# A change to a kernel

A Trainium2 kernel in Tile. Each change is traced through the code before it is run; then its result is given, and at the end why.

## The reference

~~~python
import numpy as np
def setup_inputs():
    B, S, D = 8, 8192, 512
    return {
        "x": np.random.randn(B, S, D).astype(np.float32),
        "lengths": np.random.randint(16, S, size=(B,)).astype(np.int64),
        "w": np.random.randn(D, D).astype(np.float32),
    }
def reference(x, lengths, w):
    B, S, D = x.shape
    pos = np.arange(S)[None, :, None]
    mask = (pos < lengths[:, None, None]).astype(np.float32)
    masked = x * mask
    cs = np.cumsum(masked, axis=1)
    midpoints = (lengths // 2).clip(0)
    b_idx = np.arange(B)
    mid_features = cs[b_idx, midpoints, :]
    return np.matmul(mid_features[:, None, :], w).squeeze(1).astype(np.float32)
import numpy as _np_drawn
_drawn = setup_inputs
def setup_inputs():
    _np_drawn.random.seed(118111574)
    return _drawn()
~~~

## The kernel

This version passes the check below.

~~~python
from contextlib import ExitStack, contextmanager
import concourse.bass as bass
import concourse.tile as tile
from concourse import mybir
from concourse._compat import with_exitstack
from concourse.ordered_engine_set import OrderedEngineSet
F32 = mybir.dt.float32
I32 = mybir.dt.int32
BF16 = mybir.dt.bfloat16
ALU = mybir.AluOpType
ds = bass.ds
P = 128
@with_exitstack
def kernel_body(
    ctx: ExitStack,
    tc: tile.TileContext,
    x: bass.AP,
    lengths: bass.AP,
    w: bass.AP,
    out: bass.AP,
):
    nc = tc.nc
    ctx.enter_context(nc.allow_non_contiguous_dma(reason="lengths"))
    B, S, D = x.shape
    G = 4
    BLK = P * G
    BLIND = 2
    NS = 3
    PER = 2 * NS
    ROUNDS = -(-(B * S // 2 // BLK - BLIND - 1) // PER)
    ITEMS = BLIND + ROUNDS * PER
    KC = D // P
    PARTS = [(256, 0, 2, 4), (128, 1, 4, 4), (64, 3, 4, 2)]
    CUTS = [0, 2, 3, 4]
    WT = G * B
    RR = -(-B // NS)
    xf = x.rearrange("b s d -> (b s) d")
    lens_words = lengths.tensor.reshape([B]).bitcast(I32).ap().rearrange("(o t) -> o t", o=1)
    ctx.enter_context(
        tc.tile_critical(sync_engine=mybir.EngineType.Pool, no_gpsimd_drain=True)
    )
    def sb(name, shape, dt=F32):
        return ctx.enter_context(nc.sbuf_tensor(name, shape, dt))
    def ps(name, shape):
        return ctx.enter_context(nc.psum_tensor(name, shape, F32))
    def sem(name):
        return tc.alloc_semaphore(name)
    first = sb("first", [P, BLIND, G, D])
    xt = sb("xt", [P, NS, 2, G, D])
    last = sb("last", [P, G, D])
    rem = sb("rem", [P, NS, G, D])
    wt = sb("wt", [P, KC, D])
    lens1 = sb("lens1", [1, 2 * NS * RR], I32)
    len_f = sb("len_f", [1, B])
    len_i = sb("len_i", [P, B], I32)
    ones = sb("ones", [1, P])
    zero = sb("zero", [1, P])
    idle = sb("idle", [P, P])
    tick = sb("tick", [P, 1], BF16)
    special = sb("special", [P, B])
    one8 = sb("one8", [P, B])
    cnt, blocks, has, usual, begin = [sb(n, [P, B + (n == "begin")], I32 if n in ("cnt", "blocks") else F32)
                                      for n in ("cnt", "blocks", "has", "usual", "begin")]
    K = S // 2 // BLK
    steps = sb("steps", [1, B, K], I32)
    above = sb("above", [1, B, K])
    usual1, begin1 = [sb(n + "1", [1, B + (n == "begin")]) for n in ("usual", "begin")]
    step_c = sb("step_c", [1, B - 1])
    step_a = sb("step_a", [1, B - 1])
    item = sb("item", [P, ITEMS], I32)
    item_a = sb("item_a", [1, ITEMS], I32)
    since = sb("since", [P, B + 1, ITEMS])
    part_a = sb("part_a", [1, ITEMS, B - 1])
    sum_a = sb("sum_a", [1, ITEMS])
    addr = sb("addr", [1, ITEMS], I32)
    row_last = sb("row_last", [1, 1], I32)
    cur_first = sb("cur_first", [P, BLIND, B])
    cur = sb("cur", [P, NS, 2, B])
    e_last = sb("e_last", [P, B])
    cap = sb("cap", [P, B, G], I32)
    pid = sb("pid", [P, 1], I32)
    m4 = sb("m4", [P, 1], I32)
    sh = sb("sh", [P, 1], I32)
    bits = sb("bits", [P, G], I32)
    thr_i = sb("thr_i", [P, 2], I32)
    thr = sb("thr", [P, G], I32)
    table = sb("table", [P, max(B * (WT + 1), NS * RR * WT)])
    cur_rem = sb("cur_rem", [P, NS, WT])
    fold_i = sb("fold_i", [P, B], I32)
    fold = sb("fold", [P, B])
    s_sb = sb("s_sb", [P, D])
    t_sb = sb("t_sb", [P, KC, 32])
    o_sb = [sb(f"o_sb{h}", [B, D // 2]) for h in range(2)]
    s_ps = ps("s_ps", [P, D])
    t_ps = ps("t_ps", [P, D])
    o_ps = ps("o_ps", [P, D])
    n_ps = ps("n_ps", [P, D])
    idle_ps = ps("idle_ps", [P, D])
    s_done, s_free, s_full = [[sem(f"{n}{k}") for k in range(NS)] for n in ("done", "free", "full")]
    s_rdone, s_rfree, s_rem = [[sem(f"{n}{q}") for q in range(NS)] for n in ("rdone", "rfree", "rem")]
    s_last = [sem(f"last{h}") for h in range(len(CUTS) - 1)]
    s_first = [sem(f"first{b}") for b in range(BLIND)]
    s_w, s_len1, s_out = sem("w"), sem("len1"), sem("out")
    s_pool, s_dve, s_pe, s_act = sem("pool"), sem("dve"), sem("pe"), sem("act")
    def take(eng, s, n):
        eng.wait_ge(s, n).then_inc(s, -n)
    def pairs(eng, n, body, k=0, most=NS):
        if k < most:
            with eng.If_cmp(n, 2 * k + 1, "IS_GE"):
                body(k)
                pairs(eng, n, body, k + 1, most)
    def rounds_of(eng, n, least):
        assert all((i + PER - 1) * 43 >> 8 == -(-i // PER) for i in range(ITEMS))
        to = eng.alloc_register(f"{eng.engine.name}_rounds")
        eng.reg_alu(to, n, PER - 1, ALU.add)
        eng.reg_alu(to, to, 43, ALU.mult)
        eng.reg_alu(to, to, 8, ALU.logical_shift_right)
        eng.reg_alu(to, to, least, ALU.max)
        return eng.snap(to, min_val=least, max_val=ROUNDS)
    def less(eng, n, by):
        eng.reg_alu(n, n, by, ALU.subtract)
        eng.reg_alu(n, n, 0, ALU.max)
    DVE_SEL, DVE_ADDR, DVE_N, DVE_FIRST, DVE_MASK, DVE_ALL = 2, 15, 6, 32, 49, 58
    DVE_LAST = DVE_ALL + 6
    PE_ALL, PE_SUM, PE_OUT = 2, 3, 4
    nc.sync.dma_start(out=lens1[:, :2 * B], in_=lens_words).then_inc(s_len1, 16)
    nc.scalar.dma_start(out=wt[:], in_=w.rearrange("(p kc) d -> p kc d", kc=KC)).then_inc(s_w, 16)
    for b in range(BLIND):
        nc.sync.dma_start(
            out=first[:, b], in_=xf[b * S:b * S + BLK].rearrange("(p g) d -> p g d", g=G)
        ).then_inc(s_first[b], 16)
    block = nc.Block(no_gpsimd_drain=True)
    block.__enter__()
    @contextmanager
    def ending(eng, name, hint):
        eng.br(name)
        with nc.body(name, valid_engines=OrderedEngineSet([eng.engine])):
            yield
            eng.br(f"{name}_end").branch_hint(hint)
        nc.switch_bb(f"{name}_end")
    def rows(eng, at, base, offset, count):
        eng.reg_alu(at, base, offset, ALU.add)
        return xf[ds(eng.snap(at), count)]
    @block.sync
    def _(sp):
        hint = sp.mark_branch_hint_location()
        off, left, apart = [sp.alloc_register(f"sp_{n}") for n in ("off", "left", "apart")]
        at = [sp.alloc_register(f"sp_at{i}") for i in range(2)]
        facts = [sp.alloc_register(f"sp_fact{i}") for i in range(2)]
        sp.reg_mov(off, BLIND + 2)
        def load(k):
            take(sp, s_free[k], 1)
            def block(h, n=1):
                to = xt[:, k].rearrange("p h g d -> p (h g) d")[:, h * G:(h + n) * G]
                sp.dma_start(
                    out=to, in_=xf[ds(sp.snap(at[h]), n * BLK)].rearrange("(p g) d -> p g d", g=n * G)
                ).then_inc(s_full[k], 16)
            sp.reg_alu(apart, at[1], at[0], ALU.subtract)
            with sp.If_cmp(left, 2 * k + 2, "IS_GE"):
                with sp.If_cmp(apart, BLK, "IS_EQ"):
                    block(0, 2)
                    sp.sem_inc(s_full[k], 16)
                with sp.Else():
                    block(0)
                    block(1)
            with sp.Else():
                block(0)
                sp.sem_inc(s_full[k], 16)
            if k == NS - 1:
                sp.wait_ge(s_dve, DVE_ALL)
            sp.load(at, addr[:, ds(sp.snap(off, min_val=BLIND + 2, max_val=ITEMS - 2), 2)])
            sp.reg_alu(off, off, 2, ALU.add)
            sp.reg_alu(off, off, ITEMS - 2, ALU.min)
        sp.wait_ge(s_dve, DVE_ADDR)
        sp.load([left] + at, addr[:, BLIND - 1:BLIND + 2])
        with sp.Fori(0, rounds_of(sp, left, 1)):
            pairs(sp, left, load)
            less(sp, left, PER)
        sp.wait_ge(s_dve, DVE_ALL)
        sp.load([facts[0]], addr[:, :1])
        sp.load([facts[1]], row_last[:])
        with sp.If_cmp(facts[0], 1, "IS_GE"):
            from_rows = xf[ds(sp.snap(facts[1]), BLK)].rearrange("(p g) d -> p g d", g=G)
            for h, (a, b) in enumerate(zip(CUTS, CUTS[1:])):
                sp.dma_start(out=last[:, a:b], in_=from_rows[:, a:b]).then_inc(s_last[h], 16)
        with ending(sp, "sp_last", hint):
            sp.wait_ge(s_dve, DVE_LAST)
            sp.dma_start(out=out[:, :D // 2], in_=o_sb[0][:]).then_inc(s_out, 16)
    @block.scalar
    def _(act):
        hint = act.mark_branch_hint_location()
        alu = act.reg_alu
        base, at, t = [act.alloc_register(f"act_{n}") for n in ("base", "at", "t")]
        words = [act.alloc_register(f"act_n{i}") for i in range(2 * NS)]
        pair, top = act.alloc_register("act_pair"), 2 * NS * (RR - 1)
        some = act.alloc_register("act_some")
        act.reg_mov(base, 0)
        act.reg_mov(pair, 0)
        act.reg_mov(some, B)
        act.memzero(lens1[:, 2 * B:])
        for q in range(NS):
            act.memzero(rem[:, q]).then_inc(s_rfree[q], 1)
        act.wait_ge(s_len1, 16)
        with act.Fori(0, RR):
            act.load(words, lens1[:, ds(act.snap(pair, min_val=0, max_val=top), 2 * NS)])
            def rest(q):
                n = words[2 * q]
                alu(t, n, 1, ALU.logical_shift_right)
                alu(t, t, 1, ALU.add)
                alu(n, t, n, ALU.min)
                take(act, s_rfree[q], 1)
                for count, start, step, g in PARTS:
                    alu(t, n, count, ALU.bitwise_and)
                    with act.If_cmp(t, 1, "IS_GE"):
                        alu(t, n, ~(2 * count - 1), ALU.bitwise_and)
                        act.dma_start(
                            out=rem[start::step, q, :g],
                            in_=rows(act, at, base, t, count).rearrange("(p g) d -> p g d", g=g),
                        ).then_inc(s_rem[q], 16)
                    with act.Else():
                        act.sem_inc(s_rem[q], 16)
                alu(at, n, ~63, ALU.bitwise_and)
                alu(at, at, base, ALU.add)
                alu(t, n, 63, ALU.bitwise_and)
                def load_last(count):
                    to = rem[3::4, q, 2:] if count > 32 else rem[3:4 * count:4, q, 2:3]
                    act.dma_start(
                        out=to,
                        in_=xf[ds(act.snap(at), count)].rearrange("(g p) d -> p g d", g=to.shape[1]),
                    ).then_inc(s_rem[q], 16)
                with act.If_cmp(t, 33, "IS_GE"):
                    load_last(64)
                with act.Else():
                    with act.If_cmp(t, 17, "IS_GE"):
                        load_last(32)
                    with act.Else():
                        with act.If_cmp(t, 1, "IS_GE"):
                            load_last(16)
                        with act.Else():
                            act.sem_inc(s_rem[q], 16)
                alu(base, base, S, ALU.add)
            for q in range(NS):
                if q < B - NS * (RR - 1):
                    rest(q)
                else:
                    with act.If_cmp(some, q + 1, "IS_GE"):
                        rest(q)
            less(act, some, NS)
            alu(pair, pair, 2 * NS, ALU.add)
            alu(pair, pair, top, ALU.min)
        with ending(act, "act_last", hint):
            act.wait_ge(s_pe, PE_OUT)
            for j in range(2):
                copy = act.copy(out=o_sb[1][:, j * P:(j + 1) * P], in_=o_ps[64 + 32 * j:64 + 32 * j + B, :P])
            copy.then_inc(s_act, 1)
            act.wait_ge(s_act, 1)
            act.dma_start(out=out[:, D // 2:], in_=o_sb[1][:]).then_inc(s_out, 16)
    @block.gpsimd
    def _(pool):
        for a, b, one in ((0, BLIND, 2), (BLIND, B - 1, 1), (B - 1, B, 2)):
            pool.iota(steps[:, a:b], pattern=[[0, b - a], [2 * BLK, K]], base=one * 2 * BLK - 2,
                      channel_multiplier=0)
        pool.iota(item[:], pattern=[[1, ITEMS]], base=0, channel_multiplier=0)
        pool.iota(item_a[:], pattern=[[BLK, ITEMS]], base=BLK - BLIND * BLK, channel_multiplier=0)
        pool.iota(pid[:], pattern=[[0, 1]], base=0, channel_multiplier=1)
        pool.iota(thr_i[:], pattern=[[P, 2]], base=0, channel_multiplier=1)
        pool.iota(fold_i[:], pattern=[[-1, B]], base=128, channel_multiplier=1).then_inc(s_pool, 1)
        for k in range(NS):
            pool.sem_inc(s_free[k], 1)
        pool.memset(tick[:], 1.0)
        pool.memset(idle[:], 1.0).then_inc(s_pool, 1)
    @block.vector
    def _(dve):
        done = 0
        hint = dve.mark_branch_hint_location()
        def step(do, *args, **kw):
            nonlocal done
            if done:
                dve.wait_ge(s_dve, done)
            do(*args, **kw).then_inc(s_dve, 1)
            done += 1
        def shape(ap, *to):
            return ap.to_broadcast(to)
        step(dve.memset, ones[:], 1.0)
        step(dve.memset, zero[:], 0.0)
        assert done == DVE_SEL
        step(dve.memset, one8[:], 1.0)
        step(dve.memset, step_c[:], float(S))
        step(dve.memset, step_c[:, BLIND - 1:BLIND], float(S - BLK))
        dve.wait_ge(s_len1, 16)
        step(dve.tensor_copy, out=len_f[:], in_=lens1[:, :2 * B:2])
        assert done == DVE_N, done
        def sinces(begin, a, b):
            parts = begin.shape[0]
            step(dve.tensor_tensor, out=since[:parts, 1:B, a:b],
                 in0=shape(item[:parts, a:b].unsqueeze(1), parts, B - 1, b - a),
                 in1=shape(begin[:, 1:B].unsqueeze(2), parts, B - 1, b - a), op=ALU.is_ge)
        def addresses(a, b):
            step(dve.tensor_tensor, out=part_a[:, a:b],
                 in0=since[:1, 1:B, a:b].rearrange("p b i -> p i b"),
                 in1=shape(step_a[:].unsqueeze(1), 1, b - a, B - 1), op=ALU.mult)
            step(dve.tensor_reduce, out=sum_a[:, a:b], in_=part_a[:, a:b], axis=mybir.AxisListType.X, op=ALU.add)
            step(dve.tensor_tensor, out=addr[:, a:b], in0=item_a[:, a:b], in1=sum_a[:, a:b], op=ALU.add)
        dve.wait_ge(s_pool, 1)
        step(dve.tensor_tensor, out=above[:], in0=shape(lens1[:, :2 * B:2].unsqueeze(2), 1, B, K), in1=steps[:],
             op=ALU.is_ge)
        step(dve.tensor_reduce, out=usual1[:], in_=above[:], axis=mybir.AxisListType.X, op=ALU.add)
        step(dve.tensor_tensor_scan, out=begin1[:, 1:], data0=one8[:1], data1=usual1[:],
             initial=float(BLIND), op0=ALU.mult, op1=ALU.add)
        step(dve.tensor_scalar, out=addr[:, 1:2], in0=begin1[:, B:], scalar1=float(-BLIND), scalar2=None, op0=ALU.add)
        step(dve.scalar_tensor_tensor, out=step_a[:], in0=usual1[:, :B - 1], scalar=float(-BLK), in1=step_c[:],
             op0=ALU.mult, op1=ALU.add)
        sinces(begin1, BLIND, BLIND + PER)
        addresses(BLIND, BLIND + PER)
        assert done == DVE_ADDR, done
        step(dve.memset, special[:], 0.0)
        step(dve.memset, special[:, :BLIND], 1.0)
        step(dve.memset, special[:, B - 1:], 1.0)
        step(dve.memset, since[:, :1], 1.0)
        step(dve.memset, since[:, B:], 0.0)
        step(dve.memset, cur_first[:], 0.0)
        step(dve.memset, bits[:], 256)
        step(dve.memset, thr[:], 0)
        step(dve.memset, table[:], 0.0)
        dve.wait_ge(s_pe, 1)
        step(dve.tensor_copy, out=len_i[:], in_=n_ps[:, :B])
        step(dve.tensor_scalar, out=cnt[:], in0=len_i[:], scalar1=1, scalar2=None, op0=ALU.logical_shift_right)
        step(dve.tensor_scalar, out=cnt[:], in0=cnt[:], scalar1=1, scalar2=None, op0=ALU.add)
        step(dve.tensor_tensor, out=cnt[:], in0=cnt[:], in1=len_i[:], op=ALU.min)
        step(dve.tensor_scalar, out=blocks[:], in0=cnt[:], scalar1=9, scalar2=None, op0=ALU.logical_shift_right)
        step(dve.scalar_tensor_tensor, out=has[:], in0=blocks[:], scalar=1.0, in1=special[:],
             op0=ALU.is_ge, op1=ALU.mult)
        step(dve.tensor_copy, out=cur_first[:].rearrange("p k b -> p (k b)")[:, ::B + 1], in_=has[:, :BLIND])
        step(dve.tensor_copy, out=addr[:, :1], in_=has[:1, B - 1:])
        assert done == DVE_FIRST, done
        step(dve.tensor_tensor, out=usual[:], in0=blocks[:], in1=has[:], op=ALU.subtract)
        step(dve.tensor_tensor_scan, out=begin[:, 1:], data0=one8[:], data1=usual[:],
             initial=float(BLIND), op0=ALU.mult, op1=ALU.add)
        sinces(begin, 0, ITEMS)
        step(dve.tensor_tensor, out=cur[:].rearrange("p k h b -> p b (k h)"), in0=since[:, :B, BLIND:BLIND + PER],
             in1=since[:, 1:, BLIND:BLIND + PER], op=ALU.subtract)
        step(dve.tensor_scalar, out=m4[:], in0=pid[:], scalar1=3, scalar2=None, op0=ALU.bitwise_and)
        step(dve.tensor_scalar, out=pid[:], in0=pid[:], scalar1=1, scalar2=None, op0=ALU.bitwise_and)
        step(dve.tensor_scalar, out=sh[:], in0=m4[:], scalar1=1, scalar2=None, op0=ALU.is_gt)
        step(dve.tensor_scalar, out=sh[:], in0=sh[:], scalar1=1, scalar2=None, op0=ALU.add)
        step(dve.tensor_tensor, out=sh[:], in0=sh[:], in1=pid[:], op=ALU.mult)
        step(dve.tensor_tensor, out=bits[:], in0=bits[:], in1=shape(sh[:], P, G),
             op=ALU.logical_shift_right)
        step(dve.tensor_scalar, out=m4[:], in0=m4[:], scalar1=3, scalar2=None, op0=ALU.is_equal)
        step(dve.tensor_tensor, out=bits[:, 2:], in0=bits[:, 2:], in1=shape(m4[:], P, 2),
             op=ALU.subtract)
        step(dve.tensor_scalar, out=thr_i[:], in0=thr_i[:], scalar1=2, scalar2=None,
             op0=ALU.logical_shift_right)
        step(dve.tensor_tensor, out=thr[:, 2:], in0=thr_i[:], in1=shape(m4[:], P, 2), op=ALU.mult)
        tab = table[:, :B * (WT + 1)].rearrange("p (b q) -> p b q", b=B)
        step(dve.tensor_tensor, out=cap[:], in0=shape(cnt[:].unsqueeze(2), P, B, G),
             in1=shape(bits[:].unsqueeze(1), P, B, G), op=ALU.bitwise_and)
        step(dve.tensor_tensor, out=tab[:, :, 0:G * B:B], in0=cap[:],
             in1=shape(thr[:].unsqueeze(1), P, B, G), op=ALU.is_gt)
        rests = table[:, :NS * RR * WT].rearrange("p (r q w) -> p r q w", q=NS, w=WT)
        step(dve.tensor_copy, out=cur_rem[:], in_=rests[:, 0])
        assert done == DVE_MASK, done
        addresses(BLIND + PER, ITEMS)
        step(dve.tensor_scalar, out=row_last[:], in0=blocks[:1, B - 1:], scalar1=BLK,
             scalar2=(B - 1) * S - BLK, op0=ALU.mult, op1=ALU.add)
        step(dve.memset, t_ps[:, :P], 0.0)
        step(dve.memset, e_last[:], 0.0)
        step(dve.memset, e_last[:, B - 1:], 1.0)
        step(dve.tensor_scalar, out=fold_i[:], in0=fold_i[:], scalar1=31, scalar2=None,
             op0=ALU.bitwise_and)
        step(dve.tensor_scalar, out=fold[:], in0=fold_i[:], scalar1=0, scalar2=None,
             op0=ALU.is_equal)
        assert done == DVE_ALL, done
        dve.wait_ge(s_dve, done)
        left, at, of, some = [dve.alloc_register(f"dve_{n}") for n in ("left", "at", "of", "some")]
        dve.load([left], addr[:, 1:2])
        dve.reg_mov(at, BLIND + PER)
        dve.reg_mov(of, 1)
        dve.reg_mov(some, B - NS)
        with dve.Fori(1, rounds_of(dve, left, RR)):
            less(dve, left, PER)
            def weights(k):
                take(dve, s_done[k], 1)
                here = ds(dve.snap(at, min_val=BLIND + PER, max_val=ITEMS - PER) + 2 * k, 2)
                dve.tensor_tensor(
                    out=cur[:, k], in0=since[:, :B, here].rearrange("p b h -> p h b"),
                    in1=since[:, 1:, here].rearrange("p b h -> p h b"), op=ALU.subtract,
                ).then_inc(s_free[k], 1)
            for k in range(NS):
                pairs(dve, left, weights, k, k + 1)
                with dve.If_cmp(some, k + 1, "IS_GE"):
                    take(dve, s_rdone[k], 1)
                    dve.tensor_copy(
                        out=cur_rem[:, k],
                        in_=rests[:, ds(dve.snap(of, min_val=1, max_val=RR - 1), 1), k].rearrange("p o w -> p (o w)"),
                    ).then_inc(s_rfree[k], 1)
            less(dve, some, NS)
            dve.reg_alu(at, at, PER, ALU.add)
            dve.reg_alu(at, at, ITEMS - PER, ALU.min)
            dve.reg_alu(of, of, 1, ALU.add)
            dve.reg_alu(of, of, RR - 1, ALU.min)
        dve.wait_ge(s_pe, PE_ALL)
        for h in range(2):
            step(dve.tensor_copy, out=s_sb[:, 2 * P * h:2 * P * (h + 1)], in_=s_ps[:, 2 * P * h:2 * P * (h + 1)])
        dve.wait_ge(s_pe, PE_SUM)
        for h in range(2):
            step(dve.transpose, out=t_sb[:, 2 * h:2 * h + 2].rearrange("p k c -> p (k c)"),
                 in_=t_ps[:, :P].rearrange("p (c k) -> p k c", k=KC)[:, 2 * h:2 * h + 2])
        with ending(dve, "dve_last", hint):
            dve.wait_ge(s_pe, PE_OUT)
            for j in range(2):
                step(dve.tensor_copy, out=o_sb[0][:, j * P:(j + 1) * P], in_=o_ps[32 * j:32 * j + B, :P])
        assert done == DVE_LAST, done
    @block.tensor
    def _(pe):
        def add(j, weights, rows):
            return pe.matmul(s_ps[32 * j:32 * j + B], lhsT=weights, rhs=rows,
                             start=False, stop=False, skip_group_check=True,
                             tile_position=(0, 32 * j))
        def add_column(j, weights, row):
            return pe.matmul(t_ps[32 * j:32 * j + B, :P], lhsT=weights, rhs=row[:, P * j:P * (j + 1)],
                             start=False, stop=False, skip_group_check=True,
                             tile_position=(0, 32 * j))
        def keep_busy(n=1):
            for _ in range(n):
                pe.matmul(idle_ps[:], lhsT=idle[:], rhs=idle[:, :1].to_broadcast((P, D)), start=True, stop=True)
        def tell():
            pe.matmul(idle_ps[:1, :1], lhsT=tick[:], rhs=tick[:], start=True,
                      stop=True).then_inc(s_pe, 1)
        pe.addr_align(256, offset=80, max_nops=0)
        hint = pe.mark_branch_hint_location()
        pe.wait_ge(s_dve, DVE_SEL)
        pe.matmul(s_ps[:], lhsT=zero[:], rhs=zero[:, :1].to_broadcast((1, D)), start=True,
                  stop=False, skip_group_check=True)
        pe.wait_ge(s_dve, DVE_N)
        pe.matmul(n_ps[:, :B], lhsT=ones[:], rhs=len_f[:], start=True, stop=True).then_inc(s_pe, 1)
        pe.wait_ge(s_pool, 2)
        keep_busy()
        left, some, has_last = [pe.alloc_register(f"pe_{n}") for n in ("left", "some", "has")]
        pe.wait_ge(s_dve, DVE_FIRST)
        pe.load([has_last, left], addr[:, :2])
        pe.reg_mov(some, B)
        rounds = rounds_of(pe, left, RR)
        for b in range(BLIND):
            keep_busy(b)
            pe.wait_ge(s_first[b], 16)
            for j in range(G):
                add(j, cur_first[:, b], first[:, b, j])
        BUSY = [3, 1, 0]
        pe.wait_ge(s_dve, DVE_MASK)
        with pe.Fori(0, rounds):
            def add_pair(k):
                keep_busy(BUSY[k])
                take(pe, s_full[k], 32)
                with pe.If_cmp(left, 2 * k + 2, "IS_GE"):
                    for j in range(G):
                        add(j, cur[:, k, 1], xt[:, k, 1, j])
                for j in range(G):
                    mm = add(j, cur[:, k, 0], xt[:, k, 0, j])
                mm.then_inc(s_done[k], 1)
            for k in range(NS):
                pairs(pe, left, add_pair, k, k + 1)
                with pe.If_cmp(some, k + 1, "IS_GE"):
                    take(pe, s_rem[k], 16 * (len(PARTS) + 1))
                    for j in range(G):
                        mm = add(j, cur_rem[:, k, j * B:(j + 1) * B], rem[:, k, j])
                    mm.then_inc(s_rdone[k], 1)
            less(pe, left, PER)
            less(pe, some, NS)
        tell()
        def add_last(h):
            pe.wait_ge(s_last[h], 16)
            for g in range(CUTS[h], CUTS[h + 1]):
                for j in range(4):
                    mm = add_column(j, e_last[:], last[:, g])
            return mm
        def fold_half(h):
            pe.wait_ge(s_dve, DVE_ALL + 1 + h)
            for j in range(2 * h, 2 * h + 2):
                mm = add_column(j, fold[:], s_sb)
            return mm
        with pe.If_cmp(has_last, 1, "IS_GE"):
            add_last(0)
            fold_half(0)
            add_last(1)
            fold_half(1)
            add_last(2).then_inc(s_pe, 1)
        with pe.Else():
            fold_half(0)
            fold_half(1).then_inc(s_pe, 1)
        with ending(pe, "product", hint):
            pe.wait_ge(s_w, 16)
            for kc in range(KC):
                if kc % 2 == 0:
                    pe.wait_ge(s_dve, DVE_ALL + 3 + kc // 2)
                for j in range(4):
                    mm = pe.matmul(o_ps[32 * j:32 * j + B, :P], lhsT=t_sb[:, kc, :B],
                                   rhs=wt[:, kc, j * P:(j + 1) * P],
                                   start=(kc == 0), stop=(kc == KC - 1), tile_position=(0, 32 * j))
            mm.then_inc(s_pe, 1)
    block.__exit__(None, None, None)
    nc.sync.wait_ge(s_out, 32)
_INS = ['x', 'lengths', 'w']
_OUTS = [((8, 512), 'float32')]
def kernel(**inputs):
    import numpy as _np
    import concourse.bacc as _bacc
    import concourse.tile as _tile
    from concourse import mybir as _mybir
    from concourse.bass_utils import run_bass_kernel_spmd as _run
    nc = _bacc.Bacc("TRN2", target_bir_lowering=False, num_devices=1)
    arrays, args = {}, []
    for name in _INS:
        a = _np.ascontiguousarray(inputs[name])
        if a.dtype.kind in "iu":
            a = a.astype(_np.int64)
        arrays[f"in_{name}_dram"] = a
        args.append(nc.dram_tensor(f"in_{name}_dram", a.shape, _mybir.dt.from_np(a.dtype), kind="ExternalInput").ap())
    for i, (shape, dtype) in enumerate(_OUTS):
        dt = _mybir.dt.from_np(_np.dtype(dtype))
        args.append(nc.dram_tensor(f"out_{i}_dram", shape, dt, kind="ExternalOutput").ap())
    with _tile.TileContext(nc) as tc:
        kernel_body(tc, *args)
    r = _run(nc, [arrays], core_ids=[0])
    got = tuple(r.results[0][f"out_{i}_dram"] for i in range(len(_OUTS)))
    return got[0]
~~~

## The check

Each version is built for the chip and then run in the instruction-level simulator with its race detector on. The run must end, and the outputs must be finite and agree with the reference within bounds. A version can fail by a data race, a semaphore race, a deadlock, NaN or inf, wrong values, a read of memory that it has not written, or a refusal by the build. The simulator fills memory that was never written with NaN and refuses most reads of bytes that still belong to an earlier tile. Tile gives a tile its slot at its first write; tiles of one tag take their slots in the order in which the code first writes them, while other ready work may be reordered; a deadlock over slots is found when the kernel is built. The race detector takes semaphore waits and drains, with what follows from them, as order. Queue order serves between TensorE's matmuls and transposes, except in the row-tile case below; on another engine it does not order a compute instruction's write after an earlier compute instruction's read, whatever the distance. It also counts as data races, when nothing orders them, two engines on one PSUM bank and 32-partition quadrant, reads included; two matmuls from different row tiles of one tiling mode into one bank and quadrant; and two Pool instructions in which different Q7 cores both read or both write the same 16 partitions, the cores being counted from each operand's start partition. A wait on an engine's compute instruction covers its earlier compute instructions. Most reads of SBUF or PSUM bytes last written under another tensor's name are refused, padding included.

## Change 1, to the kernel above

~~~diff
--- before.py
+++ after.py
@@ -31,7 +31,8 @@
     ITEMS = BLIND + ROUNDS * PER
     KC = D // P
     PARTS = [(256, 0, 2, 4), (128, 1, 4, 4), (64, 3, 4, 2)]
-    CUTS = [0, 2, 3, 4]
+    ENDS = [(slice(0, 2), slice(0, D)), (slice(2, 3), slice(0, D)),
+            (slice(3, 4), slice(0, D // 2)), (slice(3, 4), slice(D // 2, D))]
     WT = G * B
     RR = -(-B // NS)
     xf = x.rearrange("b s d -> (b s) d")
@@ -98,7 +99,7 @@
     idle_ps = ps("idle_ps", [P, D])
     s_done, s_free, s_full = [[sem(f"{n}{k}") for k in range(NS)] for n in ("done", "free", "full")]
     s_rdone, s_rfree, s_rem = [[sem(f"{n}{q}") for q in range(NS)] for n in ("rdone", "rfree", "rem")]
-    s_last = [sem(f"last{h}") for h in range(len(CUTS) - 1)]
+    s_last = [sem(f"last{h}") for h in range(len(ENDS))]
     s_first = [sem(f"first{b}") for b in range(BLIND)]
     s_w, s_len1, s_out = sem("w"), sem("len1"), sem("out")
     s_pool, s_dve, s_pe, s_act = sem("pool"), sem("dve"), sem("pe"), sem("act")
@@ -121,10 +122,13 @@
         eng.reg_alu(n, n, by, ALU.subtract)
         eng.reg_alu(n, n, 0, ALU.max)
     DVE_SEL, DVE_ADDR, DVE_N, DVE_FIRST, DVE_MASK, DVE_ALL = 2, 15, 6, 32, 49, 58
-    DVE_LAST = DVE_ALL + 6
-    PE_ALL, PE_SUM, PE_OUT = 2, 3, 4
+    DVE_LAST = DVE_ALL + 5
+    PE_ALL, PE_SUM, PE_OUT = 2, 3, 5
     nc.sync.dma_start(out=lens1[:, :2 * B], in_=lens_words).then_inc(s_len1, 16)
-    nc.scalar.dma_start(out=wt[:], in_=w.rearrange("(p kc) d -> p kc d", kc=KC)).then_inc(s_w, 16)
+    for h in range(2):
+        nc.scalar.dma_start(
+            out=wt[:, 2 * h:2 * h + 2], in_=w[D // 2 * h:D // 2 * (h + 1)].rearrange("(p k) d -> p k d", k=2)
+        ).then_inc(s_w, 16)
     for b in range(BLIND):
         nc.sync.dma_start(
             out=first[:, b], in_=xf[b * S:b * S + BLK].rearrange("(p g) d -> p g d", g=G)
@@ -181,8 +185,8 @@
         sp.load([facts[1]], row_last[:])
         with sp.If_cmp(facts[0], 1, "IS_GE"):
             from_rows = xf[ds(sp.snap(facts[1]), BLK)].rearrange("(p g) d -> p g d", g=G)
-            for h, (a, b) in enumerate(zip(CUTS, CUTS[1:])):
-                sp.dma_start(out=last[:, a:b], in_=from_rows[:, a:b]).then_inc(s_last[h], 16)
+            for h, (some, columns) in enumerate(ENDS):
+                sp.dma_start(out=last[:, some, columns], in_=from_rows[:, some, columns]).then_inc(s_last[h], 16)
         with ending(sp, "sp_last", hint):
             sp.wait_ge(s_dve, DVE_LAST)
             sp.dma_start(out=out[:, :D // 2], in_=o_sb[0][:]).then_inc(s_out, 16)
@@ -248,12 +252,14 @@
             less(act, some, NS)
             alu(pair, pair, 2 * NS, ALU.add)
             alu(pair, pair, top, ALU.min)
+        act.wait_ge(s_pe, PE_ALL)
+        act.copy(out=s_sb[:, D // 2:], in_=s_ps[:, D // 2:]).then_inc(s_act, 1)
         with ending(act, "act_last", hint):
             act.wait_ge(s_pe, PE_OUT)
             for j in range(2):
                 copy = act.copy(out=o_sb[1][:, j * P:(j + 1) * P], in_=o_ps[64 + 32 * j:64 + 32 * j + B, :P])
             copy.then_inc(s_act, 1)
-            act.wait_ge(s_act, 1)
+            act.wait_ge(s_act, 2)
             act.dma_start(out=out[:, D // 2:], in_=o_sb[1][:]).then_inc(s_out, 16)
     @block.gpsimd
     def _(pool):
@@ -400,12 +406,11 @@
             dve.reg_alu(of, of, 1, ALU.add)
             dve.reg_alu(of, of, RR - 1, ALU.min)
         dve.wait_ge(s_pe, PE_ALL)
+        step(dve.tensor_copy, out=s_sb[:, :D // 2], in_=s_ps[:, :D // 2])
         for h in range(2):
-            step(dve.tensor_copy, out=s_sb[:, 2 * P * h:2 * P * (h + 1)], in_=s_ps[:, 2 * P * h:2 * P * (h + 1)])
-        dve.wait_ge(s_pe, PE_SUM)
-        for h in range(2):
+            dve.wait_ge(s_pe, PE_SUM + h)
             step(dve.transpose, out=t_sb[:, 2 * h:2 * h + 2].rearrange("p k c -> p (k c)"),
-                 in_=t_ps[:, :P].rearrange("p (c k) -> p k c", k=KC)[:, 2 * h:2 * h + 2])
+                 in_=t_ps[:, P // 2 * h:P // 2 * (h + 1)].rearrange("p (c k) -> p k c", k=2))
         with ending(dve, "dve_last", hint):
             dve.wait_ge(s_pe, PE_OUT)
             for j in range(2):
@@ -417,10 +422,13 @@
             return pe.matmul(s_ps[32 * j:32 * j + B], lhsT=weights, rhs=rows,
                              start=False, stop=False, skip_group_check=True,
                              tile_position=(0, 32 * j))
-        def add_column(j, weights, row):
-            return pe.matmul(t_ps[32 * j:32 * j + B, :P], lhsT=weights, rhs=row[:, P * j:P * (j + 1)],
-                             start=False, stop=False, skip_group_check=True,
-                             tile_position=(0, 32 * j))
+        def add_columns(weights, row, halves=slice(0, 2)):
+            for j in range(4):
+                to = t_ps[32 * j:32 * j + B, :P].rearrange("b (h i) -> b h i", h=2)[:, halves]
+                of = row.rearrange("p (h j i) -> p h j i", j=4, i=P // 2)[:, :, j]
+                mm = pe.matmul(to, lhsT=weights, rhs=of, start=False, stop=False,
+                               skip_group_check=True, tile_position=(0, 32 * j))
+            return mm
         def keep_busy(n=1):
             for _ in range(n):
                 pe.matmul(idle_ps[:], lhsT=idle[:], rhs=idle[:, :1].to_broadcast((P, D)), start=True, stop=True)
@@ -468,31 +476,27 @@
             less(pe, left, PER)
             less(pe, some, NS)
         tell()
-        def add_last(h):
-            pe.wait_ge(s_last[h], 16)
-            for g in range(CUTS[h], CUTS[h + 1]):
-                for j in range(4):
-                    mm = add_column(j, e_last[:], last[:, g])
-            return mm
-        def fold_half(h):
-            pe.wait_ge(s_dve, DVE_ALL + 1 + h)
-            for j in range(2 * h, 2 * h + 2):
-                mm = add_column(j, fold[:], s_sb)
-            return mm
         with pe.If_cmp(has_last, 1, "IS_GE"):
-            add_last(0)
-            fold_half(0)
-            add_last(1)
-            fold_half(1)
-            add_last(2).then_inc(s_pe, 1)
+            pe.wait_ge(s_last[0], 16)
+            for g in range(2):
+                add_columns(e_last[:], last[:, g])
+        pe.wait_ge(s_dve, DVE_ALL + 1)
+        pe.wait_ge(s_act, 1)
+        add_columns(fold[:], s_sb[:])
+        with pe.If_cmp(has_last, 1, "IS_GE"):
+            pe.wait_ge(s_last[1], 16)
+            add_columns(e_last[:], last[:, 2])
+            for h in range(2):
+                pe.wait_ge(s_last[2 + h], 16)
+                add_columns(e_last[:], last[:, 3, ENDS[2 + h][1]], slice(h, h + 1)).then_inc(s_pe, 1)
         with pe.Else():
-            fold_half(0)
-            fold_half(1).then_inc(s_pe, 1)
+            for h in range(2):
+                tell()
         with ending(pe, "product", hint):
-            pe.wait_ge(s_w, 16)
+            pe.wait_ge(s_w, 32)
             for kc in range(KC):
                 if kc % 2 == 0:
-                    pe.wait_ge(s_dve, DVE_ALL + 3 + kc // 2)
+                    pe.wait_ge(s_dve, DVE_ALL + 2 + kc // 2)
                 for j in range(4):
                     mm = pe.matmul(o_ps[32 * j:32 * j + B, :P], lhsT=t_sb[:, kc, :B],
                                    rhs=wt[:, kc, j * P:(j + 1) * P],
~~~

### Trace

1. The diff, hunk by hunk.
- `CUTS` becomes `ENDS`, four pieces of `last`. The final G row is split into columns 0:256 and 256:512.
- `s_last` grows from three to four semaphores.
- `DVE_LAST` becomes 63 and `PE_OUT` becomes 5. `wt` is loaded by two DMAs, both on `s_w`.
- SP loads `last` by `ENDS`, one semaphore each.
- ACT gains a copy of `s_ps[:, 256:]` into `s_sb`, with an increment of `s_act`. The later wait becomes 2.
- DVE copies only `s_ps[:, :256]`, then transposes `t_ps` in two halves of 64 columns, waiting for `PE_SUM + h`.
- PE's `add_column` becomes `add_columns`. The tail is reordered and ends in two increments. The product waits for `s_w` 32 and `DVE_ALL + 2 + kc // 2`.

2. `ENDS` and the SP loads. Pieces 0 and 1 cover G rows 0:2 and 2:3. Pieces 2 and 3 cover row 3, columns 0:256 and 256:512. Together they cover `last[P, 4, 512]` exactly once. Each has its own semaphore raised by 16, and PE waits for 16 on each before its piece is read: `s_last[0]`, `s_last[1]`, then `s_last[2 + h]`. SP issues them only when `facts[0] >= 1`, and PE's `has_last` is the same word `addr[:, :1]`. The loads and waits agree.

3. The weights. Half h puts row `256h + 2p + k` of `w` at `wt[p, 2h + k]`. Both DMAs share `s_w`, but the only wait is for 32, the full total of the two, so no partial count can satisfy it.

4. Does the new layout of `t_ps` match? Column `256h + 64j + i` of a row goes to partitions 32j on, column `64h + i`. The transpose takes `t_ps[:, 64h:64h + 64]` as `(c k)`, so i = 2c + k, and each 32x32 block gives `t_sb[32j + c, 2h + k, b]`. The D index is `256h + 64j + 2c + k`, which with p = 32j + c is `256h + 2p + k`. That equals the row in `wt[p, 2h + k]`, so the contraction pairs the right rows.

5. The shapes of `add_columns`. With both halves, `to` is [8, 2, 64] and `of` is [128, 2, 64] with a step of 256 columns. For `slice(h, h + 1)` the row has 256 columns, so `h` is 1 in the rearrangement and both sides are [.., 1, 64]. The output partitions start at 32j with tile position (0, 32j), as the operand rules want. The moving count is at most 128.

6. Counts. DVE: 58 + one copy = 59, two transposes = 61, two output copies = 63 = `DVE_LAST`. PE waits for 59 before the fold, 60 before kc 0, and 61 before kc 2, which are the copy and the two transposes. `s_pe`: 1 for `n_ps`, 2 for `tell()`, 3 and 4 for the two halves or the two `tell()` calls, 5 for the product. ACT's two increments give 2. Nothing waits in a cycle: ACT waits for `s_pe` 2, PE then waits for `s_act` 1 and `s_dve` 59, and both copies need only `s_pe` 2.

7. Can the two halves of the sum be copied together? `s_ps` is `[P, D]` fp32: 512 x 4 = 2048 bytes, exactly one PSUM bank over all four quadrants. Before the change DVE alone read it, in two steps. Now the lines are

`act.wait_ge(s_pe, PE_ALL)` / `act.copy(out=s_sb[:, D // 2:], in_=s_ps[:, D // 2:])`

`dve.wait_ge(s_pe, PE_ALL)` / `step(dve.tensor_copy, out=s_sb[:, :D // 2], in_=s_ps[:, :D // 2])`

Both become free at the same value 2 of `s_pe`. DVE's own further wait is `s_dve` 58, which it set itself long before. ACT signals `s_act`, which DVE never waits for. DVE signals `s_dve` 59, which ACT does not wait for before its copy. So neither order is imposed. The columns are disjoint, but the Trainium skill's PSUM page says ScalarE and VectorE reads of one bank and quadrant collide even at disjoint columns, and asks for guarding by bank and quadrant rather than by address. The check counts such a pair, reads included, as a data race. The code path is unconditional, so it is met with any lengths. The SBUF destinations are disjoint column ranges of `s_sb`, so only the PSUM side is at issue.

8. A second place of the same kind: with `has_last`, PE raises `s_pe` to 3 after half 0 of the last row and goes on, behind `s_last[3]`, to write `t_ps[.., 64:128]`. DVE at `s_pe >= 3` transposes `t_ps[:, 0:64]`. `t_ps` is one bank too, and the four matmuls write in all four quadrants, while DVE reads all 128 partitions. PE's half 1 waits for no DVE transpose. This pair is also unordered, though only if the last batch has a full block. In the other branch the `tell()` calls write `idle_ps`, a different bank.

9. Remaining places. The fold reads all of `s_sb` after `s_dve` 59 and `s_act` 1, so both halves are written. The outputs use `o_ps` quadrants as before: ACT reads partitions 64 and 96 on, DVE 0 and 32 on, in different quadrants. `t_ps` is zeroed by DVE before `DVE_ALL`. The first adds under `has_last` no longer wait for DVE's copy, but SP issues the `last` loads only after `s_dve` 58, so `s_last[0]` carries the order after the memset.

10. Weighing. Arithmetic, counts and shapes hold, and nothing points to a refusal or a hang. The unordered ACT and DVE reads of the `s_ps` bank come first and occur on every input. The PE write against the DVE transpose in the `t_ps` bank follows later, subject to `has_last`. The forecast is a data race by PSUM bank conflict.

Verdict before the run: it fails with a data race (chance of passing: 3 in 100).

### Result

The version failed with a data race.

~~~text
PsumBankConflict: PSUM bank conflict (core 0): DVE READ(s_ps) and the earlier Activation READ(s_ps) both use PSUM bank 0, partitions 0-31, and nothing orders them: the earlier instruction is Activation instruction #20 and engine DVE is only synchronized with Activation instructions through #6.
Prior Instruction I-420 : ACT TensorCopy wait:S[pe]>=2 out=[dt.float32@s_sb_set+256:[[512, 128], [1, 256]]] in=[dt.float32@s_ps_set+256:[[512, 128], [1, 256]]]  update:S[act]++1
Current Instruction I-640 : DVE TensorCopy wait:S[dve]>=58 out=[dt.float32@s_sb_set:[[512, 128], [1, 256]]] in=[dt.float32@s_ps_set:[[512, 128], [1, 256]]]  update:S[dve]++1
~~~

## Trying a fix

Step 7 found this fault: I-420, ACT's read of `s_ps` columns 256 on, and I-640, DVE's read of columns 0 on, share PSUM bank 0, partitions 0-31; I-420 waits for `pe` 2, I-640 for its own `dve` 58. Step 8's pair in `t_ps` is mended too.

~~~diff
--- before.py
+++ after.py
@@ -254,5 +254,5 @@
             alu(pair, pair, top, ALU.min)
         act.wait_ge(s_pe, PE_ALL)
-        act.copy(out=s_sb[:, D // 2:], in_=s_ps[:, D // 2:]).then_inc(s_act, 1)
+        act.copy(out=s_sb[P // 2:], in_=s_ps[P // 2:]).then_inc(s_act, 1)
         with ending(act, "act_last", hint):
             act.wait_ge(s_pe, PE_OUT)
@@ -407,5 +407,5 @@
             dve.reg_alu(of, of, RR - 1, ALU.min)
         dve.wait_ge(s_pe, PE_ALL)
-        step(dve.tensor_copy, out=s_sb[:, :D // 2], in_=s_ps[:, :D // 2])
+        step(dve.tensor_copy, out=s_sb[:P // 2], in_=s_ps[:P // 2])
         for h in range(2):
             dve.wait_ge(s_pe, PE_SUM + h)
@@ -489,4 +489,5 @@
             for h in range(2):
                 pe.wait_ge(s_last[2 + h], 16)
+                pe.wait_ge(s_dve, DVE_ALL + 1 + h)
                 add_columns(e_last[:], last[:, 3, ENDS[2 + h][1]], slice(h, h + 1)).then_inc(s_pe, 1)
         with pe.Else():
~~~

DVE now copies partitions 0-63 and ACT 64-127, so no quadrant is shared, and the fold still waits for both. PE's half 1 waits for `s_dve` 60, the first transpose, which needs only `s_pe` 3 from half 0, so no cycle arises. No count changes. The remaining risk is a later fault in the new strided matmuls or narrower transposes, which the first message may have hidden; their shapes and layout agree, so passing is likely. Chance of passing: 89 in 100.

The patched version passed the check.

The run confirms that dividing the copies by partitions cures the reported conflict: DVE reads quadrants 0 and 1, ACT 2 and 3, and both engines still share the work. The new wait orders the `t_ps` pair; at h = 0 it repeats the wait for 59. It gives up overlap of PE's half 1 matmuls with the first transpose. No run tested that hunk alone, and the patched version was not run on a chip.

## Why change 1 failed

The rule is that two engines must not touch one PSUM bank and 32-partition quadrant without order, reads included. The check and the Trainium skill's PSUM page both state it. Before the change, DVE alone evacuated `s_ps`, so its two reads could not meet another engine's, and a single increment after the last column matmuls released both transposes.

A chip would be harmed if the reads overlap. The same page measured ScalarE reads against VectorE reads of one bank and quadrant, disjoint columns included: `PSUM_COLLISION` and mostly wrong data. This kernel was not run on a chip.

The trace in hindsight. Step 7 decided the case.

Step 9 has one false clause: "The first adds under `has_last` no longer wait for DVE's copy". They did not wait for it before either, since `add_last(0)` preceded `fold_half(0)`, whose wait was the first for that copy.

The counts 59, 61 and 63 for `s_dve`, 5 for `s_pe` and 2 for `s_act` recount correctly, and the patched version keeps them.

Step 8's second conflict was never reported: the only failing run stopped at the `s_ps` pair, and the patched version orders the `t_ps` pair. The code bears the step out, but no run shows it, nor whether the drawn lengths enter that branch.

To carry over. When a PSUM evacuation is divided between ScalarE and VectorE, check whether both parts lie in the same bank and quadrant; if they do, disjoint columns and a shared producer wait do not order the two reads.
